# A change to a kernel

A Trainium2 kernel in raw Bass. Each change is traced through the code before it is run; then its result is given, and at the end why.

## The inputs

From the reference program:

~~~python
D_MODEL = 1024
BATCH = 1
SEQ = 256
DEPTH = 2
N_MEM = 256
D_FF = 2816
EPS = 1e-6
GLA_HEADS = 4
GLA_DK = D_MODEL // 2 // GLA_HEADS
GLA_DV = D_MODEL // GLA_HEADS
GLA_GATE_RANK = 16
GLA_GATE_TAU = 16.0
GLA_CHUNK = 64
MLA_HEADS = 8
MLA_Q_RANK = 384
MLA_KV_RANK = 256
MLA_NOPE = 128
MLA_ROPE = 64
MLA_DV = 128
ROPE_BASE = 10000.0
Q_BLOCK = 128
MEM_HEADS = 4
MEM_DH = 128
MEM_Q_WIDTH = MEM_HEADS * MEM_DH
MIX_WIDTH = D_MODEL + MEM_Q_WIDTH
GLA_WIDTHS = (GLA_HEADS * GLA_DK, GLA_HEADS * GLA_DK, GLA_HEADS * GLA_DV,
              GLA_GATE_RANK, GLA_HEADS * GLA_DV, MEM_Q_WIDTH)
GLA_IN = sum(GLA_WIDTHS)
GLA_SPLITS = tuple(int(c) for c in np.cumsum(GLA_WIDTHS)[:-1])
MLA_WIDTHS = (MLA_Q_RANK, MLA_KV_RANK, MLA_ROPE, MEM_Q_WIDTH)
MLA_IN = sum(MLA_WIDTHS)
MLA_SPLITS = tuple(int(c) for c in np.cumsum(MLA_WIDTHS)[:-1])
N_GLA = (DEPTH + 1) // 2
N_MLA = DEPTH // 2
DEPTH_2 = 1
D_MIX = D_MODEL
D_LRU = D_MIX // 2
LRU_HEADS = 8
CONV_WIDTH = 4
LRU_C = 8.0
def setup_inputs(seed=0):
    out = dict(first_inputs(seed))
    for name, value in second_inputs(seed + 1).items():
        if name != "x":
            out[name + "_2"] = value
    return out
def setup_inputs(seed=0):
    import zlib
    import numpy as np
    out = dict(_drawn_inputs(seed))
    spreads = {}
    factors = {'ffn1_norm': 3.083,
     'ffn2_norm': 3.936,
     'mem_norm': 7.709,
     'memq_norm': 8.0,
     'memk_norm': 8.0,
     'gla_out_norm': 4.093,
     'mla_q_norm': 8.0,
     'mla_kv_norm': 8.0,
     'mla_qn_norm': 8.0,
     'mla_qr_norm': 8.0,
     'mla_kn_norm': 8.0,
     'mla_kr_norm': 8.0,
     'norm1_g_2': 4.01,
     'conv_b_2': 3.542,
     'lru_ba_f_2': 29.041,
     'lru_bx_f_2': 27.014,
     'lru_ba_b_2': 33.028,
     'lru_bx_b_2': 21.443,
     'norm2_g_2': 4.974,
     'normf_g_2': 22.856}
    for name, (base, spread) in spreads.items():
        noise = np.random.default_rng([zlib.crc32(name.encode()), seed]).standard_normal(out[name].shape)
        drawn = base * np.exp(spread * noise) if base else spread * noise
        out[name] = __import__('jax').numpy.asarray(drawn.astype(out[name].dtype))
    for name, factor in factors.items():
        out[name] = (out[name] * factor).astype(out[name].dtype)
    return out
~~~

## The kernel

This version passes the check below. Parts that the changes do not touch are left out, as marked.

~~~python
from contextlib import ExitStack
import concourse.bass as bass
from concourse import mybir
import numpy as np
ALU = mybir.AluOpType
ACT = mybir.ActivationFunctionType
AX = mybir.AxisListType
F32 = mybir.dt.float32
F32R = mybir.dt.float32r
BF16 = mybir.dt.bfloat16
I32 = mybir.dt.int32
P = 128
D = 1024
KD = D // P
T = 256
TT = T // P
# ... lines 17 to 23 left out
GH, GDK, GDV, GRANK, GC = 4, 128, 256, 16, 64
# ... lines 25 to 27 left out
EH, EDH = 4, 128
MEMW = EH * EDH
CAT = (D + MEMW) // P
# ... lines 31 to 94 left out
def program(nc, A, out):
    ctx = ExitStack()
    with ctx:
# ... lines 98 to 103 left out
        bulk, bulk_at = place("bulk", 10 * SLOT + ARENA)
# ... lines 105 to 208 left out
        tile_done = sem("tile_done")
        act_out = sem("act_out")
# ... lines 211 to 246 left out
        r_silu = sem("r_silu")
# ... lines 248 to 251 left out
        rs_done = sem("rs_done")
        nrm_done = sem("nrm_done")
# ... lines 254 to 293 left out
        out_act = sem("out_act")
        bias_done = sem("bias_done")
        out_done = sem("out_done")
        order, where = [], {}
        count = {"act": 0, "dve": 0}
        def plan(name, bnk, eng):
            count[eng] += 1
            where[name] = (len(order), bnk, eng, count[eng])
            order.append(name)
        def done(name):
            return where[name][0] + 1
        def out_of(name):
            _, _, eng, n = where[name]
            return (act_out if eng == "act" else dve_out), n
        def tbank(name):
            return bank(where[name][1])
        alt = ["act", "dve"]
        def plan_mem(L):
            for h in range(EH):
                plan(f"mk{L}.{h}", h, alt[h % 2])
                if h == 2:
                    plan(f"R{(1, 4)[L]}", 4, "dve")
            for s in range(2):
# ... lines 317 to 323 stand in the diff
                    plan_score(tag, i)
# ... lines 325 to 331 stand in the diff
        g = 0
        for nm in [f"q{h}" for h in range(GH)] + [f"k{h}" for h in range(GH)] + ["al"] + [f"la{h}" for h in range(GH)]:
            plan(nm, g % 8, alt[g % 2])
            g += 1
        for nm in [f"{w}{s}{t}" for w in "vr" for s in range(4) for t in range(TT)] + [f"qm0.{h}" for h in range(EH)]:
            plan(nm, g % 8, alt[g % 2])
            g += 1
        for t in range(TT):
# ... lines 340 to 346 stand in the diff
                plan(f"u{n}{hp}", 4 + (2 * n + hp) % 4, "dve")
# ... lines 348 to 354 stand in the diff
        for b in range(4):
            plan(f"gt{b}", b, alt[b % 2])
        plan_mem(1)
        for i in range(3):
            plan(f"cq{i}", i, alt[i % 2])
        for i in range(2):
            plan(f"ckv{i}", 3 + i, alt[(i + 1) % 2])
        plan("kr", 5, "dve")
        for h in range(2):
            plan(f"qm1.{h}", 6 + h, alt[h])
        for i, nm in enumerate(["ncq", "nckv", "nkr"]):
            plan(nm, i, "act")
        for h in range(2, EH):
            plan(f"qm1.{h}", 1 + h, alt[h % 2])
        g = 5
        for nms, eng in ([(f"qn{2 * pr}", f"qn{2 * pr + 1}", f"qr{pr}"), "both"] for pr in range(MH // 2)):
            for nm in nms:
                plan(nm, g % 8, alt[g % 2])
                g += 1
            if nms[2] == "qr1":
                for p in range(4):
                    plan(f"n1.{p}", g % 8, "act")
                    g += 1
        plan("rkr", g % 8, "dve")
        g += 1
        for s in range(2):
            for p in ((0, 2, 3), ())[s]:
                plan(f"nh.{p}", g % 8, "act")
# ... lines 383 to 390 left out
            for p in ((1, 4, 5), (6, 7, 8, 9))[s]:
                plan(f"nh.{p}", g % 8, "act")
# ... lines 393 to 402 left out
        plan_heads("e1", EH, scores=False)
# ... lines 404 to 481 left out
        for key in mix_slots[:-len(WOUT2)] + LATE + mix_slots[-len(WOUT2):]:
# ... lines 483 to 492 left out
            elif what == "wout2":
                home = [("squares", 0), ("arena", 4096), ("ring", 0), ("ring", 1)][WOUT2.index(key[1])]
# ... lines 495 to 518 left out
        def mix_hi_part(key):
            kind, i = hi_home[split_no[key]]
            return sq if kind == "squares" else slot(i) if kind == "ring" else view(i, SLOT)
# ... lines 522 to 533 left out
        catT = v3(0, CAT, T)
        catT_hi = v3(3072, CAT, T)
        memH = v3(15376, KD, T)
        mk = v3(3072, EH, T)
        mv = v3(4096, TT, MEMW)
        qm = v3(5120, EH, T)
# ... lines 540 to 543 left out
        q_T, k_T = v3(9216, GH, T), v3(10240, GH, T)
        bcum, gt1 = v3(11264, GH, T), v3(12288, GH, T)
        qe, ke, kdec, qi = v3(13312, GH, T), v3(14336, GH, T), v3(15360, GH, T), v3(16384, GH, T)
# ... lines 547 to 549 left out
        alpha_w = view(8208, GH * GDK)
        v_rows = ffnbuf.rearrange("p (t c) -> p t c", t=TT)
        r_rows = xn
        o_rows = xnT.rearrange("p k t -> p (k t)").rearrange("p (t c) -> p t c", t=TT)
        kd_rows = k_T.rearrange("p h t -> p (h t)").rearrange("p (t h c) -> p t h c", t=TT, h=GH)
        s_T = q_T.rearrange("p h t -> p (h t)").rearrange("p (t h c) -> p t h c", t=TT, h=GH)
        state = wall[:, 4 * SLOT:4 * SLOT + 3 * GH * GDV].rearrange("p (n h c) -> p n h c", n=3, h=GH)
        gout = view(17792, GDV)
        resetm = memT.rearrange("p k t -> p (k t)")[:, 0:GH * T]
# ... lines 559 to 733 left out
            sp.wait_ge(moe_used, 36 * 4 + 12 + 35 - RING + 1)
            w = A["w_down_2"][NE - 1].rearrange("(j p b) n -> j p b n", j=NJ, p=P)[NJ - 1]
            for h, landing in ((0, moe_ready[wide_of(47)]), (1, moe_last)):
                dst = wide(wide_of(47)).rearrange("p (b n) -> p b n", b=4)[:, :, h * HALF:(h + 1) * HALF]
                sp.dma_start(dst, w[:, :, h * HALF:(h + 1) * HALF]).then_inc(landing, 16)
            for t in range(TT):
                for h, ready in ((1, out_done), (0, out_act)):
                    sp.wait_ge(ready, t + 1)
                    sp.dma_start(out[0][t * P:(t + 1) * P, h * HALF:(h + 1) * HALF],
                                 xn[:, t, h * HALF:(h + 1) * HALF]).then_inc(stored, 16)
            sp.wait_ge(stored, 32 * TT)
        GAINS = [("ffn1", 0), ("mix", 0), ("ffn2", 0), ("ffn1", 8), ("mix", 8), ("ffn2", 8), ("norm1", 0), ("norm2", 0)]
        SPLIT_AFTER = {}
        for run in ([k for k in mix_slots if k[0] in ("memkv0", "gla")], [k for k in mix_slots if k[0] in ("memkv1", "mla")],
                    [k for k in mix_slots if k[0] == "win2"], [k for k in mix_slots if k[0] == "wout0"],
                    [k for k in mix_slots if k[0] == "wout1"]):
            for a, b in zip(run, run[2:]):
                SPLIT_AFTER[a] = b
        def y_waits(n):
            last = {1: (dn_used, NCH), 2: (wout_used, CAT // 2), 3: (dn_used, 2 * NCH), 4: (dn_used, 3 * NCH),
                    5: (wout_used, CAT), 6: (dn_used, 4 * NCH), 7: (wout_used, CAT + KD // 2)}[n]
            return [(y_bank, 3 * (n - 1) + b + 1) for b in range(3)] + [last]
        def head_piece(task, values, gain, m, n):
            return task, sqb[:, len(pieces) % 2, :], rsb[:, len(pieces) % 4, :], [(values, gain)], m, 1.0 / n
# ... lines 758 to 764 stand in the diff
        pieces.append(("nckv", view(0, 2 * T), view(4 * T, T),
                       [(ckv[:, j, :], vcol("mlakv", j)) for j in range(2)], ones, 1.0 / KVR))
        pieces.append(("nkr", view(2 * T, T), view(5 * T, T), [(krt, vcol("kr"))], blk, 1.0 / ROPE))
        for p in range(2):
            pieces.append(head_piece(f"n1.{p}", flat(mk[:, 2 * p:2 * p + 2, :]), vcol("memk", 1), ones, EDH))
        for p in range(2):
            pieces.append(head_piece(f"n1.{2 + p}", flat(qm[:, 2 * p:2 * p + 2, :]), vcol("memq", 1), ones, EDH))
        for p in (0, 2, 3, 1, 4, 5, 6, 7, 8, 9):
            if p < 2:
                v, gn, m, n = qr_T[:, 2 * p:2 * p + 2, :], "qr", blk, ROPE
            elif p < 6:
                v, gn, m, n = qn_T[:, 2 * p - 4:2 * p - 2, :], "qn", ones, NOPE
            else:
                v, gn, m, n = kn_T[:, 2 * p - 12:2 * p - 10, :], "kn", ones, NOPE
            pieces.append(head_piece(f"nh.{p}", flat(v), vcol(gn), m, n))
            if p in (7, 8):
                task, sq_, _, *rest = pieces[-1]
                pieces[-1] = (task, sq_, view((p - 7) * HALF, HALF), *rest)
        piece_no = {p[0]: i for i, p in enumerate(pieces)}
        names = [p[0] for p in pieces]
        P0, Q_IN, P1, Q_A, Q_B, K_AB = names[0:4], names[4:7], names[7:11], names[11:14], names[14:17], names[17:21]
        def parts_of(name):
            if name in ("ncq", "nckv", "nkr"):
                return {"ncq": ("cq0", "cq1", "cq2"), "nckv": ("ckv0", "ckv1"), "nkr": ("kr",)}[name]
            kind, p = name.split(".")
            p = int(p)
            if kind == "n1":
# ... lines 792 to 794 left out
        E_0 = ("e0", EH, False, D // P, 64, 0)
        E_1 = ("e1", EH, False, D // P, 160, EH)
        M_1 = ("m", MH, True, 0, 96, 2 * EH)
# ... lines 798 to 803 left out
        def _(pe):
# ... lines 805 to 939 left out
            def mem_kv(L, n):
                pe.wait_ge(memT_done, L + 1)
                for h in range(EH):
# ... lines 943 to 961 left out
            def head_score(kind, scores, i):
                begin(f"{kind[0]}.sc{i}")
                end(scores(i, tbank(f"{kind[0]}.sc{i}")))
            def head_turn(kind, h):
                tag, n, causal_, _, _, before = kind
# ... lines 967 to 975 left out
            def head_values(kind, values, h):
                tag, n, causal_, _, _, before = kind
                begin(f"{tag}.pv{h}")
                pe.wait_ge(*out_of(f"{tag}.tr{h}"))
                for mt in range(TT):
                    q0 = P if causal_ and mt else 0
                    ins = pe.matmul(tbank(f"{tag}.pv{h}")[:, q0:T], values[:, mt, h * P:(h + 1) * P],
# ... lines 983 to 985 left out
            def heads(kind, scores, values):
                n = kind[1]
                for i in range(n + 3):
                    if scores is not None and i < n:
                        head_score(kind, scores, i)
                    if 2 <= i < n + 2:
                        head_turn(kind, i - 2)
                    if i >= 3:
                        head_values(kind, values, i - 3)
            def mem_scores(h, bk):
# ... lines 996 to 1008 left out
            def project_split(L, first, last):
                for n in range(first, last):
# ... lines 1011 to 1013 left out
                    for d in range(KD):
                        for j in range(2):
                            k = 2 * s + j
                            wh, wl = [part[:, j, d * P:(d + 1) * P] for part in w]
                            c_h, c_l = [hi(c)[:, k, :] for c in (catT_hi, catT)]
# ... lines 1019 to 1051 left out
            for w, c0 in (("q", 0), ("k", 512)):
                for h in range(GH):
# ... lines 1054 to 1065 left out
            for h in range(GH):
# ... lines 1067 to 1075 left out
            for h in range(EH):
# ... lines 1077 to 1080 left out
            for t in range(TT):
                begin(f"kd{t}")
                for h in range(GH):
                    ins = pe.transpose(tbank(f"kd{t}")[:, h * P:(h + 1) * P], kdec[:, h, t * P:(t + 1) * P], ident)
                end(ins)
            for t in range(TT):
                begin(f"gs{t}")
                for h in range(GH):
# ... lines 1089 to 1091 left out
            for name in P0:
# ... lines 1093 to 1096 left out
            for n in range(3):
                t, r0 = n // 2, GC * (n % 2)
                for hp in range(2):
                    begin(f"u{n}{hp}")
                    for h in (2 * hp, 2 * hp + 1):
                        ins = pe.matmul(tbank(f"u{n}{hp}")[:, (h % 2) * GDV:(h % 2 + 1) * GDV],
                                        kd_rows[r0:r0 + GC, t, h, :], v_rows[r0:r0 + GC, t, h * GDV:(h + 1) * GDV],
                                        start=True, stop=True)
                    end(ins)
            def gla_out():
                pe.wait_ge(g_feat, 4)
                for t in range(TT):
                    pe.wait_ge(*out_of(("u01", "u21")[t]))
                    for h in range(GH):
                        name = f"go{t}{h}"
                        begin(name)
                        ins = pe.matmul(tbank(name)[:, 0:GDV], s_T[:, t, h, :], v_rows[:, t, h * GDV:(h + 1) * GDV],
                                        start=True, stop=False, skip_group_check=True)
                        for half in range(2):
                            c = 2 * t + half
                            if c:
                                q0 = t * P + half * GC
                                ins = pe.matmul(tbank(name)[half * GC:(half + 1) * GC, 0:GDV], qi[:, h, q0:q0 + GC],
                                                state[:, c - 1, h, :], start=False, stop=True, skip_group_check=True)
# ... lines 1121 to 1131 stand in the diff
            for b in range(4):
                begin(f"gt{b}")
                for kk in range(2):
                    for t in range(TT):
                        k = 2 * b + kk
                        ins = pe.transpose(tbank(f"gt{b}")[:, kk * T + t * P:kk * T + (t + 1) * P],
                                           o_rows[:, t, k * P:(k + 1) * P], ident)
                end(ins)
            pe.wait_ge(*out_of("e0.pv3"))
            pe.wait_ge(*out_of("e0.pv2"))
            project_split(0, 0, 2)
            pe.wait_ge(*out_of("gt3"))
            pe.wait_ge(*out_of("gt2"))
            project_split(0, 2, CAT // 2)
            ffn(1)
            ffn(2)
            mem_kv(1, 4)
            fed(4, 3)
            for name, c, at in (("cq0", 0, 0), ("cq1", 0, P), ("cq2", 256, 0), ("ckv0", 256, P), ("ckv1", 512, 0),
                                ("kr", 512, P)):
                w = weights(("mla", (c, 192 if c == 512 else 256)))
                begin(name)
                end(turned_split(name, w, at, XNT))
            def mem_query(h):
# ... lines 1156 to 1181 left out
            def turn_q(p):
                begin(f"rq{p}")
                pe.wait_ge(nrm_done, piece_no[f"nh.{p}"] + 1)
# ... lines 1185 to 1191 left out
            pe.wait_ge(nrm_done, piece_no["ncq"] + 1)
# ... lines 1193 to 1199 left out
            pe.wait_ge(nrm_done, piece_no["nkr"] + 1)
            end(pe.matmul(tbank("rkr")[:, 0:T], rotm, krt, start=True, stop=True))
            for name in Q_A:
# ... lines 1203 to 1205 left out
            for name in Q_B:
# ... lines 1207 to 1211 left out
            pe.wait_ge(nrm_done, piece_no["n1.3"] + 1)
            for h in range(3):
                head_score(E_1, mem_scores, h)
            up_v(1)
            head_score(E_1, mem_scores, 3)
# ... lines 1217 to 1219 left out
            heads(E_1, None, mv)
            pe.wait_ge(nrm_done, piece_no["nh.9"] + 1)
# ... lines 1222 to 1431 left out
        def _(act):
# ... lines 1433 to 1437 left out
            def feed(n, late=True):
                gname, g0 = GAINS[n]
                for b in range(4):
# ... lines 1441 to 1445 left out
                    squares(b)
            def squares(b):
                act.activation(sq[:, b * 2 * T:(b + 1) * 2 * T], flat(xT[:, 2 * b:2 * b + 2, :]),
                               ACT.Square).then_inc(nsq_done, 1)
# ... lines 1450 to 1479 left out
            def split_cat(L, first, last):
                for s in WOUT[L][first:last]:
                    act.activation(hi(catT_hi)[:, 2 * s:2 * s + 2, :], catT[:, 2 * s:2 * s + 2, :],
                                   ACT.Copy).then_inc(cat_hi, 1)
            def ffn(f):
# ... lines 1485 to 1500 left out
                def chunk(c, b, gu=True, dn=True):
                    act.wait_ge(ga_done, c + NCH * f + 1)
                    act.activation(gate_sb[:, b], gate_sb[:, b], ACT.Silu).then_inc(gate_done, 1)
# ... lines 1504 to 1523 left out
            def evac(name, dst, src=None, func=ACT.Copy, **kw):
                if where[name][2] != "act":
                    return
                act.wait_ge(tile_done, done(name))
                src = tbank(name)[:, 0:T] if src is None else src
                act.activation(dst, src, func, **kw).then_inc(act_out, 1)
            def mem_kv(L, n):
                for h in range(EH):
                    if h % 2 == 0:
                        split_ahead((f"memkv{L}", h // 2))
                    evac(f"mk{L}.{h}", mk[:, h, :])
                    if h == 2:
                        act.wait_ge(tile_done, done(f"R{n}"))
                        root(tbank(f"R{n}")[:, 0:T])
                feed_normed(n)
                for s in range(2):
                    split_ahead((f"memkv{L}", 2 + s))
                    for t in range(TT):
                        evac(f"mv{L}.{s}{t}", mv[:, t, s * CW:(s + 1) * CW])
            def piece_squares(name):
                i = piece_no[name]
                _, sq, _, vals, _, _ = pieces[i]
                if i >= 2:
                    act.wait_ge(tile_done, done(pieces[i - 2][0]))
                n = vals[0][0].shape[-1]
                for j, (v, _) in enumerate(vals):
                    ins = act.activation(sq[:, j * n:(j + 1) * n], v, ACT.Square)
                ins.then_inc(sq_done, 1)
            def piece_log(name):
                i = piece_no[name]
                _, _, rs, vals, _, inv = pieces[i]
                n = vals[0][0].shape[-1]
                if i >= 4 and name not in ("nh.8", "nh.9"):
                    act.wait_ge(nrm_done, i - 3)
                evac(name, rs[:, 0:n], tbank(name)[:, 0:n], ACT.Ln, bias=epsc, scale=inv)
            def piece_root(name):
                _, _, rs, vals, _, _ = pieces[piece_no[name]]
                n = vals[0][0].shape[-1]
                act.wait_ge(*out_of(name))
                act.activation(rs[:, 0:n], rs[:, 0:n], ACT.Exp, scale=-0.5).then_inc(rs_done, 1)
            def norm_pieces(names, ahead=0, size=4):
                for g in range(0, len(names), size):
                    group = range(g, min(g + size, len(names)))
                    for j in group:
                        while ahead < min(j + 2, len(names)):
                            piece_squares(names[ahead])
                            ahead += 1
                        piece_log(names[j])
                    for j in group:
                        piece_root(names[j])
            def head_exp(kind, i):
                tag, n, causal_, _, at, before = kind
                act.wait_ge(mx_done, before + i + 1)
                for t in range(TT):
                    m = (t + 1) * P if causal_ else T
                    ins = act.activation(pp[:, i % 4, t, 0:m], tbank(f"{tag}.sc{i}")[:, t * T:t * T + m], ACT.Exp,
                                         bias=stat(at, i, 0)[:, t:t + 1], accum_out=stat(at, i, 4)[:, t:t + 1])
                ins.then_inc(act_out, 1)
            def head_copy(kind, h):
                tag, n, causal_, _, at, before = kind
                act.wait_ge(tile_done, done(f"{tag}.tr{h}"))
                bk = tbank(f"{tag}.tr{h}")
                if causal_:
                    act.activation(pT[:, h % 2, 0:T], bk[:, 0:T], ACT.Copy)
# ... lines 1588 to 1593 stand in the diff
                    if (i, 0) in between:
                        between[i, 0]()
                    if i < n:
                        head_exp(kind, i)
                    if (i, 1) in between:
                        between[i, 1]()
                    if i >= 2:
                        head_copy(kind, i - 2)
            act.dma_start(vec, A["vecs"][:, 0:NVA + NVB]).then_inc(vec_loaded, 16)
            act.wait_ge(zero_ready, 1)
            act.activation(small[0:1, 250:251], zero_bf[0:1, 0:1], ACT.Copy)
            act.wait_ge(vec_loaded, 16)
            gname, g0 = GAINS[0]
            for b in range(4):
                if b == 3:
                    act.wait_ge(gate0_loaded, 16)
                    act.activation(hi(w_hi(0, 0, 0))[:, SLOT // 2:SLOT], slot(0)[:, SLOT // 2:SLOT], ACT.Copy).then_inc(gu_hi, 1)
                act.wait_ge(x_ready, b + 1)
                for k in (2 * b, 2 * b + 1):
                    ins = act.activation(hi(xnT)[:, k, :], xT[:, k, :], ACT.Copy, scale=vcol(gname, g0 + k))
                ins.then_inc(xnT_act, 1)
            gu_landed(act, 0, 0, 0)
            act.activation(hi(w_hi(0, 0, 1)), slot(1), ACT.Copy).then_inc(gu_hi, 1)
            for b in range(4):
                squares(b)
# ... lines 1619 to 1625 left out
            for w, c0, dst in (("q", 0, q_T), ("k", 512, k_T)):
                for h in range(GH):
                    if h % 2 == 0:
                        split_ahead(("gla", c0 + (h // 2) * CW))
                    evac(f"{w}{h}", dst[:, h, :])
            split_ahead(("gla", 1024))
            evac("al", al_T[0:GRANK, :], tbank("al")[0:GRANK, 0:T])
            for h in range(GH):
                evac(f"la{h}", gt1[:, h, :], func=ACT.Identity, bias=vcol("gla_b", h))
            for h in range(GH):
                act.wait_ge(*out_of(f"la{h}"))
            link(act.activation(bcum, gt1, ACT.Abs))
            link(act.activation(bcum, bcum, ACT.Exp, scale=-1.0))
            link(act.activation(lam8, vec[:, NVA + 16:NVA + 24], ACT.Abs))
            act.activation(small[:, 20:28], lam8, ACT.Exp, scale=-1.0).then_inc(lam_exp, 1)
            act.activation(bcum, bcum, ACT.Ln, bias=1.0).then_inc(g_ln, 1)
            split_ahead(("gla", 1024 + CW))
            act.wait_ge(g_diff, 2)
            act.activation(qi, bcum, ACT.Exp, scale=1.0 / TAU).then_inc(g_exp, 1)
            act.activation(qe, gt1, ACT.Exp, scale=1.0 / TAU).then_inc(g_exp, 1)
            act.activation(ke, gt1, ACT.Exp, scale=-1.0 / TAU).then_inc(g_exp, 1)
            act.wait_ge(g_diff, 3)
            act.activation(kdec, kdec, ACT.Exp, scale=1.0 / TAU).then_inc(g_exp, 1)
            for w, c0, dst in (("v", 1024, v_rows), ("r", 2064, r_rows)):
                for s in range(4):
                    if c0 + s > 1025:
# ... lines 1652 to 1657 stand in the diff
                evac(f"qm0.{h}", qm[:, h, :])
            for h in range(EH):
                act.wait_ge(*out_of(f"qm0.{h}"))
                act.wait_ge(*out_of(f"mk0.{h}"))
            piece_squares(P0[0])
            piece_squares(P0[1])
# ... lines 1664 to 1673 stand in the diff
                        act.wait_ge(*out_of(f"go{t}{h}"))
                        if t:
                            act.wait_ge(go_ssq, h + 1)
                        act.activation(gt1[:, h, :], o_rows[:, t, h * GDV:(h + 1) * GDV], ACT.Square,
                                       accum_out=small[:, 32 + 4 * t + h:33 + 4 * t + h]).then_inc(go_ssq, 1)
            def gla_root():
                act.wait_ge(go_ssq, TT * GH)
                act.activation(small[:, 32:40], small[:, 32:40], ACT.Sqrt, bias=epsc, scale=1.0 / GDV).then_inc(go_ssq, 1)
            def cat_part(L, n, last):
                act.wait_ge(*out_of(last))
                split_cat(L, n, n + 1)
            head_exp(E_0, 0)
            head_exp(E_0, 1)
            split_mix(("wout0", WOUT[0][0]))
            head_exp(E_0, 2)
# ... lines 1689 to 1697 stand in the diff
            split_ahead(("wout0", WOUT[0][0]))
            for b in range(4):
                evac(f"gt{b}", catT[:, 2 * b:2 * b + 2, :], tbank(f"gt{b}"))
            for b in range(4):
                act.wait_ge(*out_of(f"gt{b}"))
            split_cat(0, 2, CAT // 2)
            for s in WOUT[0][1:-2]:
                split_ahead(("wout0", s))
            act.wait_ge(wout_used, 3)
            split_gu(1, 0, 0)
            feed(2)
            ffn(1)
            feed(3)
            ffn(2)
            feed(4, late=False)
            mem_kv(1, 4)
            for name, c, dst in (("cq0", 0, cq[:, 0, :]), ("cq1", None, cq[:, 1, :]), ("cq2", 256, cq[:, 2, :]),
                                 ("ckv0", None, ckv[:, 0, :]), ("ckv1", 512, ckv[:, 1, :]), ("kr", None, krt)):
                if c is not None:
                    split_ahead(("mla", (c, 192 if c == 512 else 256)))
                evac(name, dst)
            def mem_query(h):
                if h % 2 == 0:
                    split_ahead(("mla", (704 + (h // 2) * CW, 256)))
# ... lines 1722 to 1732 left out
            def roots(names):
                for name in names:
                    piece_log(name)
                for name in names:
                    piece_root(name)
            mem_query(0)
            mem_query(1)
            roots(Q_IN)
            mem_query(2)
            mem_query(3)
            up_q(0)
            up_q(1)
            roots(P1)
            up_q(2)
            up_q(3)
            roots(Q_A)
            up_k(0)
            up_v(0)
            roots(Q_B)
            up_k(1)
            for name in K_AB:
                piece_log(name)
            for h in range(3):
                head_exp(E_1, h)
# ... lines 1757 to 1764 stand in the diff
                        (6, 0): lambda: cat_part(1, 2, "m.pv1"), (8, 0): lambda: cat_part(1, 3, "m.pv3")})
            cat_part(1, 4, "m.pv5")
            cat_part(1, 5, "m.pv7")
            for s in WOUT[1][:-2]:
                split_ahead(("wout1", s))
            act.wait_ge(wout_used, CAT // 2 + 1)
            split_gu(3, 0, 1)
            feed(5)
            ffn(3)
            feed(6)
            act.dma_start(fc, A["four"]).then_inc(four_loaded, 16)
            act.wait_ge(rw_zero, 1)
            act.dma_start(rw[:, :, 0:NE], A["w_router_2"].rearrange("(k p) e -> p k e", p=P)).then_inc(router_loaded, 16)
            act.dma_start(gain2, A["norm2_g_2"].rearrange("(p k) -> p k", k=KD)).then_inc(gain2_loaded, 16)
            act.dma_start(normf, A["normf_g_2"].partition_broadcast(P)).then_inc(normf_loaded, 16)
            for i in range(2, 6):
                split_mix(("win2", i))
            act.activation(small[:, 46:47], epsc, ACT.Sqrt)
            evac("R6", rrow, func=ACT.Sqrt, bias=epsc)
            for s in WOUT2[:3]:
                split_mix(("wout2", s))
            for dr in range(2):
                r_, i_, a_, b_ = lru_bufs(dr)
                for w, buf, bias in (("r", r_, "ba"), ("i", i_, "bx")):
# ... lines 1789 to 1831 left out
            def expert(e, first):
                act.wait_ge(moe_used, 12 * e + 4)
                act.activation(esilu, bank(0), ACT.Silu).then_inc(es_done, 1)
# ... lines 1835 to 1858 left out
        def _(dve):
# ... lines 1860 to 1911 left out
            def split_cat(L, first, last):
                for n in range(first, last):
                    s = WOUT[L][n]
                    dve.wait_ge(cat_hi, L * CAT // 2 + n + 1)
                    c = catT[:, 2 * s:2 * s + 2, :]
                    dve.tensor_tensor(hi(catT)[:, 2 * s:2 * s + 2, :], c, as32(catT_hi)[:, 2 * s:2 * s + 2, :],
# ... lines 1918 to 1984 left out
            def evac(name, dst, src=None):
                if where[name][2] != "dve":
                    return
                dve.wait_ge(tile_done, done(name))
                dve.tensor_copy(dst, tbank(name)[:, 0:T] if src is None else src).then_inc(dve_out, 1)
            def mem_kv(L, n):
                for h in range(EH):
# ... lines 1992 to 2000 left out
            def norm_pieces(names):
                for name in names:
                    i = piece_no[name]
                    _, _, rs, vals, _, _ = pieces[i]
                    dve.wait_ge(rs_done, i + 1)
                    for v, gain in vals:
                        ins = dve.scalar_tensor_tensor(out=v, in0=v, scalar=gain, in1=rs[:, 0:v.shape[-1]],
                                                       op0=ALU.mult, op1=ALU.mult)
                    ins.then_inc(nrm_done, 1)
            def head_max(kind, i):
                tag, n, causal_, cat0, at, before = kind
                bk = tbank(f"{tag}.sc{i}")
                dve.wait_ge(tile_done, done(f"{tag}.sc{i}"))
# ... lines 2014 to 2021 left out
            def head_norm(kind, h):
                tag, n, causal_, cat0, at, before = kind
                dve.wait_ge(*out_of(f"{tag}.sc{h}"))
                link(dve.reciprocal(stat(at, h, 6), stat(at, h, 4)))
                for t in range(TT):
                    m = (t + 1) * P if causal_ else T
                    pr = pp[:, h % 4, t, 0:m]
                    ins = dve.tensor_scalar(pr, pr, stat(at, h, 6)[:, t:t + 1], None, ALU.mult)
                ins.then_inc(pn_done, 1)
            def head_out(kind, h):
                evac(f"{kind[0]}.pv{h}", catT[:, kind[3] + h, :])
            def heads(kind, between={}):
                n = kind[1]
                for i in range(n + 3):
                    if i < n:
                        head_max(kind, i)
                    if 1 <= i <= n:
                        head_norm(kind, i - 1)
                    if i >= 3:
                        head_out(kind, i - 3)
# ... lines 2042 to 2058 left out
            for w, c0, dst in (("q", 0, q_T), ("k", 512, k_T)):
                for h in range(GH):
# ... lines 2061 to 2065 left out
            for h in range(GH):
# ... lines 2067 to 2078 left out
            dve.tensor_tensor(f1.rearrange("p (c s) -> p c s", s=GC), cv,
                              cv[:, :, GC // 2 - 1:GC // 2].broadcast_to([P, GH * T // GC, GC]),
                              ALU.subtract).then_inc(g_diff, 2)
            dve.tensor_tensor(flat(kdec).rearrange("p (c s) -> p c s", s=GC),
                              cv[:, :, GC - 1:GC].broadcast_to([P, GH * T // GC, GC]), cv,
# ... lines 2084 to 2087 left out
            for h in range(GH):
# ... lines 2089 to 2100 left out
            for w, c0, dst in (("v", 1024, v_rows), ("r", 2064, r_rows)):
# ... lines 2102 to 2106 left out
            for h in range(EH):
# ... lines 2108 to 2113 left out
            for t in range(TT):
                dve.wait_ge(tile_done, done(f"gs{t}"))
                dve.copy_predicated(s_T[:, t], gmask.unsqueeze(1).broadcast_to([P, GH, P]),
                                    tbank(f"gs{t}").rearrange("p (h c) -> p h c", h=GH)).then_inc(dve_out, 1)
# ... lines 2118 to 2132 left out
            def gla_rows(t, of):
                for h in of:
                    evac(f"go{t}{h}", o_rows[:, t, h * GDV:(h + 1) * GDV])
            def gated(t):
                if t == 0:
                    dve.wait_ge(go_ssq, TT * GH + 1)
                    link(dve.reciprocal(small[:, 32:40], small[:, 32:40]))
                    dve.wait_ge(rg_done, 1)
                for h in range(GH):
                    o = o_rows[:, t, h * GDV:(h + 1) * GDV]
                    ins = dve.scalar_tensor_tensor(out=o, in0=o, scalar=small[:, 32 + 4 * t + h:33 + 4 * t + h],
                                                   in1=r_rows[:, t, h * GDV:(h + 1) * GDV], op0=ALU.mult, op1=ALU.mult)
                ins.then_inc(og_done, 1)
            states(0)
            dve.wait_ge(gain_scaled, 3)
            norm_pieces(P0)
            head_max(E_0, 0)
            states(1)
            head_max(E_0, 1)
            states(2)
            head_max(E_0, 2)
            gla_rows(0, (0, 1, 2))
            head_max(E_0, 3)
            gla_rows(0, (3,))
            head_norm(E_0, 0)
            gla_rows(1, (0, 1))
            head_norm(E_0, 1)
            gla_rows(1, (2, 3))
# ... lines 2161 to 2171 stand in the diff
            split_ahead(("wout0", WOUT[0][0]))
            for b in range(4):
                evac(f"gt{b}", catT[:, 2 * b:2 * b + 2, :].rearrange("p a b -> p (a b)"), tbank(f"gt{b}"))
            split_cat(0, 2, CAT // 2)
            for s in WOUT[0][1:-2]:
                split_ahead(("wout0", s))
            split_gu(1, 0, 0)
            feed(2, 1.0)
            ffn(1)
            feed(3, 0.5)
            ffn(2)
            for b in range(4):
                take(4, b, 0.5)
            mem_kv(1, 4)
            for name, c, dst in (("cq0", 0, cq[:, 0, :]), ("cq1", None, cq[:, 1, :]), ("cq2", 256, cq[:, 2, :]),
                                 ("ckv0", None, ckv[:, 0, :]), ("ckv1", 512, ckv[:, 1, :]), ("kr", None, krt)):
                if c is not None:
                    split_ahead(("mla", (c, 192 if c == 512 else 256)))
                evac(name, dst)
            cos, sin = rope_t[:, 0:T], rope_t[:, T:2 * T]
            def squares(name):
                i = piece_no[name]
                _, sq_, _, vals, _, _ = pieces[i]
                for part in parts_of(name):
                    dve.wait_ge(*out_of(part))
                dve.wait_ge(tile_done, done(pieces[i - 2][0]))
                n_ = vals[0][0].shape[-1]
                for j, (v, _) in enumerate(vals):
                    ins = dve.tensor_tensor(sq_[:, j * n_:(j + 1) * n_], v, v, ALU.mult)
                ins.then_inc(sq_done, 1)
# ... lines 2202 to 2226 left out
                dve.wait_ge(tile_done, done(f"rq{p}"))
                dve.tensor_tensor(tp, tbank(f"rq{p}").rearrange("p (h t) -> p h t", h=2),
                                  sin.unsqueeze(1).broadcast_to([P, 2, T]), ALU.mult).then_inc(dve_out, 1)
                link(dve.tensor_tensor(q2, q2, cos.unsqueeze(1).broadcast_to([P, 2, T]), ALU.mult))
                dve.wait_ge(*out_of(f"rq{p}"))
                dve.tensor_tensor(q2, q2, tp, ALU.add).then_inc(rope_done, 1)
            for name in Q_IN:
                squares(name)
            mem_query(0)
            mem_query(1)
            mem_query(2)
            norm_pieces(Q_IN)
            mem_query(3)
            squares("n1.0")
            squares("n1.1")
            up_q(0)
            up_q(1)
            squares("n1.2")
            squares("n1.3")
            up_q(2)
            norm_pieces(P1)
            up_q(3)
            squares("nh.0")
            squares("nh.2")
# ... lines 2251 to 2275 stand in the diff
            norm_pieces(K_AB[2:])
            for h in range(1, EH):
                head_out(E_1, h)
            heads(M_1, {(2, 1): lambda: split_cat(1, 0, 1), (3, 1): lambda: split_cat(1, 1, 2), (7, 1): lambda: split_cat(1, 2, 3),
                        (9, 1): lambda: split_cat(1, 3, 4)})
            split_cat(1, 4, CAT // 2)
            dve.wait_ge(mix_split, split_no[("wout1", WOUT[1][1])] + 1)
            for s in WOUT[1][:-2]:
                split_ahead(("wout1", s))
            split_gu(3, 0, 1)
            feed(5, 1.0)
            ffn(3)
            feed(6, 0.5)
            def scaled(name, dst):
                dve.wait_ge(tile_done, done(name))
                dve.tensor_tensor(dst, tbank(name)[:, 0:T], rrow, ALU.mult).then_inc(dve_out, 1)
            def convolve(i):
                dve.wait_ge(*out_of(f"lx{i}"))
                c = conv[:, i, :]
                link(dve.tensor_scalar(c, ul[:, i, 0:T], vcol("conv_w", i), vcol("conv_b", i), ALU.mult, ALU.add))
                for k in range(1, CONV):
                    ins = dve.scalar_tensor_tensor(out=c, in0=ul[:, i, k:k + T], scalar=vcol("conv_w", 4 * k + i), in1=c,
                                                   op0=ALU.mult, op1=ALU.add)
                    if k < CONV - 1:
# ... lines 2300 to 2457 left out
        def _(pool):
# ... lines 2459 to 2498 left out
            pool.wait_ge(r_silu, 1)
            pool.wait_ge(gout_loaded, 16)
            for t in range(TT):
                for h in range(GH):
                    rv = r_rows[:, t, h * GDV:(h + 1) * GDV]
# ... lines 2504 to 2567 left out
def kernel(**inputs):
# ... lines 2569 to 2575 left out
    host.update(const=constants(), rope=rope_constants(), four=fourier_constants(), vecs=vectors(host))
    for name, a in host.items():
# ... lines 2578 to 2580 left out
        args[name] = nc.dram_tensor(f"in_{name}", a.shape, _mybir.dt.from_np(a.dtype), kind="ExternalInput").ap()
    out = nc.dram_tensor("out_0", (1, T, D), F32, kind="ExternalOutput").ap()
# ... lines 2583 to 2585 left out
~~~

## The check

Each version is built for the chip and then run in the instruction-level simulator with its race detector on. The run must end, and the outputs must be finite and agree with the reference within bounds. A version can fail by a data race, a semaphore race, a deadlock, NaN or inf, wrong values, a read of memory that it has not written, or a refusal by the build. The simulator fills memory that was never written with NaN and refuses most reads of bytes that still belong to an earlier tile.

## Change 1, to the kernel above

~~~diff
--- before.py
+++ after.py
@@ -317,7 +317,7 @@
                 for t in range(TT):
                     plan(f"mv{L}.{s}{t}", 4 + 2 * s + t, alt[t])
         def plan_score(tag, i):
-            plan(f"{tag}.sc{i}", (0, 1, 6)[i % 3], "act")
+            plan(f"{tag}.sc{i}", (0, 1, 3 if tag == "e0" else 6)[i % 3], "act")
         def plan_heads(tag, n, scores=True):
             for i in range(n + 3):
                 if scores and i < n:
@@ -325,7 +325,7 @@
                 if 2 <= i < n + 2:
                     plan(f"{tag}.tr{i - 2}", 2 + i % 2, "act")
                 if i >= 3:
-                    plan(f"{tag}.pv{i - 3}", 4 + i % 2, "dve")
+                    plan(f"{tag}.pv{i - 3}", 4 + i % 2, "act" if tag == "e0" else "dve")
         for b in range(4):
             plan(f"mh{b}", 4 + b, alt[b % 2])
         plan_mem(0)
@@ -340,7 +340,7 @@
             plan(f"kd{t}", 4 + t, alt[t])
         for t in range(TT):
             plan(f"gs{t}", 6 + t, "dve")
-        for p in range(4):
+        for p in (0, 2, 1, 3):
             plan(f"n0.{p}", p, "act")
         for n in range(3):
             for hp in range(2):
@@ -348,7 +348,7 @@
         for i in range(3):
             plan_score("e0", i)
         for n in range(TT * GH):
-            plan(f"go{n // GH}{n % GH}", (2, 3, 4, 5, 7)[n % 5], "dve")
+            plan(f"go{n // GH}{n % GH}", (2, 6, 4, 5, 7)[n % 5], "dve")
             if n == 2:
                 plan_score("e0", 3)
         plan_heads("e0", EH, scores=False)
@@ -758,7 +758,6 @@
         pieces = []
         for p in range(2):
             pieces.append(head_piece(f"n0.{p}", flat(mk[:, 2 * p:2 * p + 2, :]), vcol("memk", 0), ones, EDH))
-        for p in range(2):
             pieces.append(head_piece(f"n0.{2 + p}", flat(qm[:, 2 * p:2 * p + 2, :]), vcol("memq", 0), ones, EDH))
         pieces.append(("ncq", flat(tmp)[:, 0:3 * T], view(3 * T, T),
                        [(cq[:, j, :], vcol("mlaq", j)) for j in range(3)], ones, 1.0 / QR))
@@ -1121,11 +1120,13 @@
                         end(ins)
                         if t == 0 and h == 2:
                             head_score(E_0, mem_scores, 3)
-            pe.wait_ge(nrm_done, len(P0))
+            pe.wait_ge(nrm_done, 2)
+            for h in range(3):
+                if h == 2:
+                    pe.wait_ge(nrm_done, len(P0))
+                head_score(E_0, mem_scores, h)
             pe.wait_ge(*out_of("mv0.11"))
             pe.wait_ge(*out_of("mv0.10"))
-            for h in range(3):
-                head_score(E_0, mem_scores, h)
             gla_out()
             heads(E_0, None, mv)
             pe.wait_ge(og_done, TT)
@@ -1588,6 +1589,8 @@
                     act.activation(pT[:, h % 2, 3 * P:4 * P], bk[:, 3 * P:4 * P], ACT.Copy).then_inc(act_out, 1)
                 else:
                     act.activation(pT[:, h % 2, :], bk, ACT.Copy).then_inc(act_out, 1)
+            def head_out(kind, h):
+                evac(f"{kind[0]}.pv{h}", catT[:, kind[3] + h, :])
             def heads(kind, between={}):
                 n = kind[1]
                 for i in range(n + 2):
@@ -1652,6 +1655,10 @@
                         split_ahead(("gla", c0 + s * CW))
                     for t in range(TT):
                         evac(f"{w}{s}{t}", dst[:, t, s * CW:(s + 1) * CW])
+            for s in range(4):
+                for t in range(TT):
+                    act.wait_ge(*out_of(f"r{s}{t}"))
+            act.activation(r_rows, r_rows, ACT.Silu).then_inc(r_silu, 1)
             for h in range(EH):
                 if h % 2 == 0:
                     split_ahead(("gla", 3088 + (h // 2) * CW))
@@ -1664,10 +1671,6 @@
             for t in range(TT):
                 evac(f"kd{t}", kd_rows[:, t].rearrange("p h c -> p (h c)"), tbank(f"kd{t}"))
             norm_pieces(P0, ahead=2)
-            for s in range(4):
-                for t in range(TT):
-                    act.wait_ge(*out_of(f"r{s}{t}"))
-            act.activation(r_rows, r_rows, ACT.Silu).then_inc(r_silu, 1)
             def gla_squares():
                 for t in range(TT):
                     for h in range(GH):
@@ -1689,9 +1692,14 @@
             head_exp(E_0, 3)
             act.activation(small[:, 46:47], epsc, ACT.Sqrt)
             gla_squares()
+            head_copy(E_0, 0)
             gla_root()
-            for h in range(EH):
-                head_copy(E_0, h)
+            head_copy(E_0, 1)
+            for h in range(2):
+                head_out(E_0, h)
+                head_copy(E_0, h + 2)
+            for h in range(2, EH):
+                head_out(E_0, h)
             cat_part(0, 0, "e0.pv1")
             cat_part(0, 1, "e0.pv3")
             split_mix(("wout0", WOUT[0][1]))
@@ -1757,8 +1765,9 @@
             for name in K_AB:
                 piece_root(name)
             up_v(1)
+            head_copy(E_1, 0)
             head_exp(E_1, 3)
-            for h in range(EH):
+            for h in range(1, EH):
                 head_copy(E_1, h)
             heads(M_1, {(1, 1): lambda: cat_part(1, 0, "e1.pv1"), (2, 1): lambda: cat_part(1, 1, "e1.pv3"),
                         (3, 0): lambda: split_mix(("wout1", WOUT[1][0])), (5, 0): lambda: split_mix(("wout1", WOUT[1][1])),
@@ -2161,11 +2170,7 @@
             head_norm(E_0, 2)
             head_norm(E_0, 3)
             gated(0)
-            head_out(E_0, 0)
-            head_out(E_0, 1)
             gated(1)
-            head_out(E_0, 2)
-            head_out(E_0, 3)
             split_cat(0, 0, 2)
             dve.wait_ge(mix_split, split_no[("wout0", WOUT[0][0])] + 1)
             split_mix(("wout0", WOUT[0][1]))
@@ -2251,25 +2256,28 @@
             turn_k()
             squares("nh.3")
             up_k(0)
+            norm_pieces(Q_A)
+            squares(Q_B[0])
+            squares(Q_B[1])
             up_v(0)
-            norm_pieces(Q_A)
-            for name in Q_B:
-                squares(name)
+            squares(Q_B[2])
             turn_q(0)
             up_k(1)
             squares("nh.6")
             squares("nh.7")
-            norm_pieces(Q_B)
+            norm_pieces(Q_B[:1])
             squares("nh.8")
+            norm_pieces(Q_B[1:2])
             squares("nh.9")
+            norm_pieces(Q_B[2:])
             for h in range(3):
                 head_max(E_1, h)
             head_norm(E_1, 0)
             up_v(1)
             head_norm(E_1, 1)
             head_max(E_1, 3)
+            head_norm(E_1, 2)
             turn_q(1)
-            head_norm(E_1, 2)
             norm_pieces(K_AB[:2])
             head_norm(E_1, 3)
             head_out(E_1, 0)
~~~

### Trace

1. Hunks, in order.
- `plan_score`: `e0.sc2` moves from bank 6 to 3.
- `plan_heads`: `e0.pv0..3` (banks 5,4,5,4) change owner from "dve" to "act"; `act_out` and `dve_out` numbering shifts.
- `n0.p` is planned in order 0,2,1,3, bank p.
- `go01` (n=1) and `go12` (n=6) move from bank 3 to 6.
- `pieces`: P0 becomes n0.0 (mk 0:2), n0.2 (qm 0:2), n0.1 (mk 2:4), n0.3 (qm 2:4).
- PE: scores 0,1 wait `nrm_done`≥2, score 2 waits ≥4; `mv0.1x` waits follow the scores.
- ACT: new `head_out`, writing `catT[:, 8+h]`.
- ACT: Silu on `r_rows` with its waits moves ahead of the `qm0` evacuations (two hunks).
- ACT: E_0 tail interleaves `head_copy`, `gla_root`, `head_out`.
- ACT: `head_copy(E_1, 0)` moves ahead of `head_exp(E_1, 3)`.
- DVE: `head_out(E_0, ·)` removed.
- DVE: `norm_pieces(Q_A)`, `squares`, `norm_pieces(Q_B)`, `head_norm(E_1, 2)` reordered.

2. Do counts match issue order? `done(name)` is the plan index plus one, so PE must issue in plan order. PE loops `for name in P0`: n0.0, n0.2, n0.1, n0.3, equal to the plan; then u00..u21, sc0..2, go tiles with sc3 after go02. ACT plan: n0 ×4, sc0..3, then `plan_heads` gives tr0, tr1, pv0, tr2, pv1, tr3, pv2, pv3. ACT code: copy 0, copy 1, out 0, copy 2, out 1, copy 3, out 2, out 3: identical. DVE loses four plan entries and four `evac` increments together. For e1, the plan of sc3 relative to tr0 is in left-out lines 393 to 401; step 8 takes this up.

3. P0 norms. `rsb` index is 0..3, `sqb` alternates 0,1,0,1, and `piece_squares` for i=2,3 waits `done(pieces[i - 2][0])`, the matmul that read that `sqb` half. DVE increments `nrm_done` in list order, so value 2 means mk 0:2 and qm 0:2 are normalised, the operands of heads 0 and 1. Score 2 waits for 4, and score 3 comes later on PE. `mem_scores` has its body left out; by its argument it takes head h. Gains follow the piece (`memk`, `memq`). The waits cover the reads.

4. Banks around E_0. Order per bank: 0: n0.0, sc0, sc3. 1: n0.1, sc1. 2: n0.2, go00, go11, tr0, tr2. 3: n0.3, sc2, tr1, tr3. 6: gs0, u10, go01, go12. `begin` is left out, so its waits are not quoted. sc1 in bank 1 follows n0.1, now piece 2, which `nrm_done`≥2 does not name. The chain still covers it: `norm_pieces(P0, ahead=2)` issues all four `piece_log` before any `piece_root`. Every task listed here passes through `begin(name)`, and the plan records bank and evacuating engine for that purpose; whether it waits so is not printed. sc2 over n0.3 is closed by `nrm_done`≥4, which needs `rs_done` 4, which waits `out_of("n0.3")`. go01 on bank 6 no longer follows sc2's Exp; it follows u10, whose state go01's second half reads after `out_of("u01")` is irrelevant to, so that reuse also rests on `begin`.

5. Cycle in the E_0 tail? ACT `head_copy(E_0, 0)` waits tr0. PE tr0 needs go13 issued and `head_norm(E_0, 0)`; both precede `gated(0)` on DVE and need only `head_exp`, issued earlier. ACT then runs `gla_root`. Copy 1 needs tr1 (`head_norm` 1, bank 3 after sc2's Exp). pv0 needs copy 0; tr2 needs copy 0 and `head_norm` 2; pv2 (bank 5) needs out 0; pv3 (bank 4) needs out 1. All precede in ACT order. DVE `gated(0)` waits `go_ssq` 9 from `gla_root`, which depends only on copy 0's wait and `go_ssq` 8. No cycle forms.

6. New ACT write `catT[:, 8+h]`: arena offsets 8·256=2048 to 3072, below `mk` at 3072. Its readers: ACT `cat_part` waits `out_of("e0.pv1")`, `out_of("e0.pv3")`, now on `act_out`; `act_out` counts one queue, which the Trainium skill (PSUM — Partial Sum Buffer) gives as strict FIFO for ScalarE, so pv1's count covers pv0. DVE `split_cat` waits `cat_hi`; PE waits pv3 and pv2. Earlier users of 2048..3072: `split_ahead` targets and lines 540 to 543 are left out. The write stands behind `tile_done` for pv h, which follows every earlier PE read. It loses DVE's position after `gated(0)`, which touches `o_rows` (`xnT`), `r_rows` (`xn`) and `small` only. `catT_hi` 8..11 lies at 5120..6144, over `qm`, read last by sc3; the write position is unchanged. ACT Copy from PSUM to SBUF in fp32 matches the other `evac` calls' operand form, and the same skill page grants ScalarE PSUM reads.

7. Silu. It waits all eight `r{s}{t}` evacuations on both semaphores, so `r_rows` is complete. Pool waits `r_silu` 1; DVE reads after `rg_done`. `r_rows` aliases `xn`, already overwritten by those evacuations. Pool's product starts earlier and reads `gout` after `gout_loaded`; `gout` at 17792 lies outside `qi` (16384..17408). Could ACT block? DVE's r evacuations (line 2101) precede its `qm0` loop and need only PE and earlier `split_ahead` calls; ACT's split for 3088 is issued in its own r loop, ahead of the Silu, feeding qm0 tasks planned after r31. The removed block takes only these waits along.

8. E_1 order. PE: sc0..2, `up_v(1)`, sc3, three left-out lines, then `heads(E_1, None, mv)`: tr0. tr0 needs DVE `head_norm(E_1, 0)`, ahead of `up_v(1)`, and no result of `head_exp(E_1, 3)` unless lines 1217 to 1219 ask for one; these plausibly hold `turn_q(1)`, waiting `nrm_done` for nh.1, given by `norm_pieces(Q_B[:1])`. No deadlock from data. The count is the question: if the plan lists sc3 before tr0 for "act", as PE order suggests, then with sc3=k, tr0=k+1, the copy now produces k and the Exp k+1. Consumers of `out_of("e1.sc3")`=k: `head_norm(E_1, 3)` reads `stat(160,3,4)` and `pp[:, 3]`, written by Exp 3.

9. Following it. The printed PE code issues sc3 before tr0; `plan_heads("e1", EH, scores=False)` at line 403 plans tr0 last, and `out_of("e1.sc3")` must exist, so `plan_score("e1", 3)` stands earlier. No hunk touches lines 393 to 403. The passing ACT order Exp 3, copy 0 confirms sc3=k, tr0=k+1. After the change `dve.wait_ge(*out_of("e1.sc3"))` is met by copy 0. Does anything else order DVE behind Exp 3? Between: `head_max` 3, `head_norm` 2, `turn_q(1)`, `norm_pieces(K_AB[:2])` waiting `rs_done` from roots issued before `up_v(1)`. None names Exp 3. So `dve.reciprocal(stat(at, 3, 6), stat(at, 3, 4))` and the `pr` scaling are unordered with Exp 3's writes. pv0 waits k+1, which is safe.

10. DVE reorder. `squares("nh.8")` (i=19) waits nh.6's matmul; `piece_log` of nh.6 (i=17) waits `nrm_done` 14, met by Q_A. `sq_done` and `nrm_done` orders are unchanged. `norm_pieces(Q_A)` before `up_v(0)` needs ACT `roots(Q_A)`, ahead of ACT's `up_k(0)`. No cycle shows.

11. Weighing. Counts stay single-engine and `act_out` gains the four that `dve_out` loses, so neither a hang nor an ambiguous wait is forecast. The swap in steps 8 and 9 leaves DVE's `head_norm(E_1, 3)` without order against ACT's `head_exp(E_1, 3)` on every schedule. The forecast is a data race on `stat`/`pp`, reported before wrong values.

Verdict before the run: it fails with a data race (chance of passing: 5 in 100).

### Result

The version failed with a data race.

~~~text
RaceCondition: Single-core race (core 0)
WRITE(bulk) without proper synchronization with prior op READ(bulk) which is DVE instruction #525, but this WRITE is only synchronized with DVE instructions through #524.
Prior Instruction I-9966 : DVE TensorScalarPtr wait:S[rs_done]>=17 out=[dt.float32@bulk_set+32768:[[38784, 128], [1, 512]]] in=[dt.float32@bulk_set+32768:[[38784, 128], [1, 512]], dt.float32@keep_set+13360:[[13952, 128], [1, 1]], dt.float32@bulk_set+27648:[[38784, 128], [1, 512]]] op0=AluOpType.mult reverse0=False op1=AluOpType.mult reverse1=False apply_transpose=False is_tensor_scalar_addr=False is_scalar_tensor_tensor=True is_tensor_tensor_scan=False negate_second_output=False  update:S[nrm_done]++1
Current Instruction I-8565 : ACT Activation wait:S[tile_done]>=144 out=[dt.float32@bulk_set+27648:[[38784, 128], [1, 512]]] in=[dt.float32@ps_set+1024:[[4096, 128], [1, 512]], dt.float32@keep_set+13089:[[13952, 128], [1, 1]], 0.0078125, 0] func=ActivationFunctionType.Ln  update:S[act_out]++1
~~~

## Trying a fix

The message sets a DVE read by instruction #525, at `bulk` offset 27648, against an ACT Ln that writes the same 512 columns and is ordered only through #524. The read waits `rs_done` 17, so it is piece 16, `nh.5`. `rsb` has four slots: piece 20, `nh.9`, reuses slot 0. `piece_log` exempts `nh.9` from its `nrm_done` wait; `squares("nh.9")` used to follow all of `norm_pieces(Q_B)` on DVE, so `tile_done` covered the read. The split call puts `norm_pieces(Q_B[2:])` after those squares. The repair supplies `nrm_done` 17, which is `i - 3`; this keeps the new DVE order. `nh.8` writes its own `view` and may stay exempt. Trace steps 8 and 9 name another fault, not this one: `head_copy(E_1, 0)` takes the `act_out` count of `e1.sc3`. No printed wait covers that, so the two ACT calls are swapped back.

~~~diff
--- before.py
+++ after.py
@@ -1555,5 +1555,5 @@
                 _, _, rs, vals, _, inv = pieces[i]
                 n = vals[0][0].shape[-1]
-                if i >= 4 and name not in ("nh.8", "nh.9"):
+                if i >= 4 and name != "nh.8":
                     act.wait_ge(nrm_done, i - 3)
                 evac(name, rs[:, 0:n], tbank(name)[:, 0:n], ACT.Ln, bias=epsc, scale=inv)
@@ -1766,6 +1766,6 @@
                 piece_root(name)
             up_v(1)
+            head_exp(E_1, 3)
             head_copy(E_1, 0)
-            head_exp(E_1, 3)
             for h in range(1, EH):
                 head_copy(E_1, h)
~~~

`nh.9`'s Ln now waits for the seventeenth normalisation. DVE reaches it after `squares("nh.9")`, and its `rs_done` comes from `roots(Q_B)`, earlier on ACT, so no cycle closes. With Exp 3 ahead of copy 0, the `act_out` counts match the plan again and `head_norm(E_1, 3)` waits for the right write. No count or space total changes. The remaining risk is a fault hidden behind this one in left-out code, such as `begin` or the E_1 turns. Chance of passing: 85 in 100.

The patched version passed the check.

The run shows that the patched version passes in the simulator; it was not run on a chip. The `nh.9` wait cures the `rsb` race and keeps the split `norm_pieces(Q_B)` calls, at the price of one added wait. The swap gives up the early `head_copy(E_1, 0)`. It rests on plan order in left-out lines, which the try states without "likely", and no run tested it alone.

## Why change 1 failed

The rule comes from the code: a four-slot `rsb` entry may be rewritten only after DVE has normalised the piece that last read it, here piece i−4. A wait for `nrm_done` i−3 orders this, and so does any other chain from that read to the write. `nh.9` was exempt from that wait.

In the passing kernel `norm_pieces(Q_B)` stood before `squares("nh.9")` on DVE, so the chain from squares through the matmul and `tile_done` to the Ln covered the read of `nh.5`.

The Trainium skill (Trainium Architecture — The Big Picture) says engines synchronize only through semaphores, so on a chip an early Ln could corrupt the scale factors of `nh.5` (not run).

The trace in hindsight. The verdict, a data race, was right, but it was reached by another cause than the one reported. Steps 8 and 9 decided it from the `head_copy(E_1, 0)` swap, a likely second fault inferred across left-out plan lines. No run reported it; the patched version takes the swap back. Step 11's "data race on `stat`/`pp`" is false as the first failure: the pair is `rsb` slot 0, `nh.5` against `nh.9`. Step 10 checked the DVE reorder for cycles and missed the exemption in `piece_log`.

Step 4 has two false phrases. "no longer follows sc2's Exp": go01 was in bank 3 and sc2 in bank 6. "whose state go01's second half reads": c=1 reads `state[:, 0]`, not the state from u10. Step 5's "need only `head_exp`" is false of go13: `gla_out` waits `g_feat` 4 and `out_of("u21")` before it. Steps 4 and 6 rested on left-out lines; the patched version keeps those hunks and passes in the simulator.

To carry over. When instructions are reordered on one engine, look on the other engines for waits that are skipped by name or index, such as `name not in (...)`, and find which order of the moved lines stood in for them. Work out the rotating slot (i % 4) to see whose read the unguarded write follows.
